# A change to a kernel

A Trainium2 kernel in raw Bass. Each change is traced through the code before it is run; then its result is given, and at the end why.

## The inputs

From the reference program:

~~~python
D_MODEL = 1024
BATCH = 1
SEQ = 1024
DEPTH = 1
HEAD_DIM = 64
POOL_WINDOWS = (2, 4, 8, 16)
POOL_GROUP = 64
POOL_WIDTH = POOL_GROUP * len(POOL_WINDOWS)
ATTN_CONFIGS = ((128, 1), (512, 4), (2048, 16))
HEADS_PER_GROUP = 4
N_ATTN_HEADS = HEADS_PER_GROUP * len(ATTN_CONFIGS)
ATTN_WIDTH = N_ATTN_HEADS * HEAD_DIM
MIX_WIDTH = POOL_WIDTH + ATTN_WIDTH
IN_PROJ_WIDTH = POOL_WIDTH + 3 * ATTN_WIDTH
ATTN_BLOCK = 64
PEER_HEADS = 8
PEER_N_KEYS = 128
PEER_N_EXPERTS = PEER_N_KEYS * PEER_N_KEYS
PEER_HALF = 128
PEER_QUERY_DIM = 2 * PEER_HALF
PEER_TOPK = 16
PEER_CHUNK = 128
RMS_EPS = 1e-6
NEG_INF = -1e30
kernel_name = "hybrid_pool_dilated_alibi_peer_block"
_drawn_inputs = setup_inputs
def setup_inputs(seed: int = 0) -> dict:
    key = jax.random.key(seed)
    ks = jax.random.split(key, 12)
    f32 = jnp.float32
    x = jax.random.normal(ks[0], (BATCH, SEQ, D_MODEL), f32)
    g_mix = 1.0 + 0.02 * jax.random.normal(ks[1], (DEPTH, D_MODEL), f32)
    w_in = jax.random.normal(ks[2], (DEPTH, D_MODEL, IN_PROJ_WIDTH), f32) * D_MODEL ** -0.5
    w_pool = jax.random.normal(ks[3], (DEPTH, len(POOL_WINDOWS), POOL_GROUP, POOL_GROUP), f32) * POOL_GROUP ** -0.5
    pool_scale = 1.0 + 0.02 * jax.random.normal(ks[4], (DEPTH, POOL_WIDTH), f32)
    w_out = jax.random.normal(ks[5], (DEPTH, MIX_WIDTH, D_MODEL), f32) * MIX_WIDTH ** -0.5
    g_ffn = 1.0 + 0.02 * jax.random.normal(ks[6], (DEPTH, D_MODEL), f32)
    w_peer_q = jax.random.normal(ks[7], (DEPTH, D_MODEL, PEER_HEADS * PEER_QUERY_DIM), f32) * D_MODEL ** -0.5
    peer_subkeys = jax.random.normal(ks[8], (DEPTH, PEER_HEADS, 2, PEER_N_KEYS, PEER_HALF), f32) * PEER_HALF ** -0.5
    peer_u = jax.random.normal(ks[9], (DEPTH, PEER_N_EXPERTS, D_MODEL), f32) * D_MODEL ** -0.5
    peer_v = jax.random.normal(ks[10], (DEPTH, PEER_N_EXPERTS, D_MODEL), f32) * PEER_HEADS ** -0.5
    g_final = 1.0 + 0.02 * jax.random.normal(ks[11], (D_MODEL,), f32)
    return {"x": x, "g_mix": g_mix, "w_in": w_in, "w_pool": w_pool, "pool_scale": pool_scale,
            "w_out": w_out, "g_ffn": g_ffn, "w_peer_q": w_peer_q, "peer_subkeys": peer_subkeys,
            "peer_u": peer_u, "peer_v": peer_v, "g_final": g_final}
def setup_inputs(seed=0):
    import zlib
    import numpy as np
    out = dict(_drawn_inputs(seed))
    spreads = {}
    factors = {'g_mix': 3.025, 'pool_scale': 9.841, 'g_final': 7.991, 'g_ffn': 8.0}
    for name, (base, spread) in spreads.items():
        noise = np.random.default_rng([zlib.crc32(name.encode()), seed]).standard_normal(out[name].shape)
        drawn = base * np.exp(spread * noise) if base else spread * noise
        out[name] = __import__('jax').numpy.asarray(drawn.astype(out[name].dtype))
    for name, factor in factors.items():
        out[name] = (out[name] * factor).astype(out[name].dtype)
    return out
~~~

## The kernel

This version passes the check below. Parts that the changes do not touch are left out, as marked.

~~~python
import concourse.bass as bass
from concourse import mybir
from contextlib import ExitStack
F32 = mybir.dt.float32
F32R = mybir.dt.float32r
U32 = mybir.dt.uint32
BF16 = mybir.dt.bfloat16
ALU = mybir.AluOpType
ACT = mybir.ActivationFunctionType
AX = mybir.AxisListType
P = 128
D = 1024
S = 1024
KC = D // P
NT = S // P
HALF = 512
# ... lines 17 to 19 left out
NRES = DIL
SPAN = 64
EPS = 1e-6
PH = 8
TOP = 16
NK = 128
# ... lines 26 to 28 left out
Q_PIECES = 2 * PH
W_OUT0 = IN_PIECES
W_Q0 = W_OUT0 + OUT_PIECES
W_U0 = W_Q0 + Q_PIECES
NGT = 3
DT = NT - NGT
DS = DT * P
# ... lines 36 to 42 stand in the diff
RING = 8
Q_ITEM0 = 12
ITEMS = NK + Q_PIECES
# ... lines 46 to 51 stand in the diff
ROWS_EARLY = 4
ROWS_QUERY = 5
ROWS_TILE = 22
ROWS_Q = 2 * ROWS_EARLY + ROWS_QUERY * Q_PIECES
ROWS_FRONT = ROWS_Q + ROWS_TILE * DT
ROWS_PAIR = 16
ROWS_C = ROWS_FRONT + ROWS_PAIR * PAIRS
ROWS_BODY_C = 7
EARLY = 20
# ... lines 61 to 66 stand in the diff
RA = 5
G_PART = 4
G_PARTS = 4
UNIT = 512
KEPT = 3
FIRST = KEPT + 1
UNITS_G = GT // VJ + GT
N_UNITS = UNITS_G * NG
VT = NGT
# ... lines 76 to 79 left out
AR = 6
# ... lines 81 to 138 left out
def window(g, b):
    if g == 2:
        return b * P, 0, P, [(b, P)]
    per = S // NRES[g] // P
# ... lines 143 to 149 left out
def build(nc, x, g_mix, w_in, w_pool, pool_scale, w_out, g_ffn, w_q, subkeys, u, u_rows, v, g_final,
          ident_c, iota_c, bias01_c, bias2_c, sel_c, edge_c, inv_c, out):
    ctx = ExitStack()
    with ctx:
        base = (nc.sbuf_base + 63) // 64 * 64
        def at(name, kb, shape, dt=F32):
            return nc.alloc_sbuf_tensor_at(name, shape, dt, offset=base + int(kb * 1024))
        def sem(name):
            return ctx.enter_context(nc.semaphore(name))
# ... lines 159 to 163 left out
        w_raw = at("w_raw", 96, [P, 2, 1024])
        w_hi = at("w_hi", 104, [P, 2, 1024], F32R)
        w_lo = at("w_lo", 112, [P, 2, 1024], F32R)
        gain = at("gain", 120, [P, D])
        ident = at("ident", 124, [P, P])
        iota = at("iota", 124.5, [P, P])
# ... lines 170 to 172 left out
        std = at("std", 126.625, [P, 3, NT])
        rstd = at("rstd", 126.75, [P, 3, NT])
        wpool = at("wpool", 127.125, [P, 2, DH])
# ... lines 176 to 181 stand in the diff
        qt = [at(f"qt{s}", 138 + 28 * s, [P, 2, S]) for s in range(2)]
        kt = [at(f"kt{s}", 146 + 28 * s, [P, 2, S]) for s in range(2)]
        vt = [at(f"vt{s}", 154 + 28 * s, [P, 12, 4 * DH]) for s in range(2)]
# ... lines 185 to 187 left out
        PADW = S + 16
        pp = at("pp", 166, [P, 2, PADW])
        pa = at("pa", 174.125, [P, 2, PADW])
        pb_ = at("pb_", 182.25, [P, PADW])
# ... lines 192 to 202 left out
        key_b = at("key_b", 187.5, [P, PH, TOP], BF16)
        delta = at("delta", 187.75, [P, PH, TOP], BF16)
        ranks = at("ranks", 188, [P, 2, TOP], BF16)
        rest_k = at("rest_k", 191, [P, 4, NK])
        rest_c = at("rest_c", 191, [P, PH, CANDS])
        cand = at("cand", 193, [P, PH, CANDS])
        ix1f = at("ix1f", 195, [P, PH, 2, TOP])
        pos = at("pos", 196, [P, 4, PH, TOP], U32)
        posf = at("posf", 198, [P, 4, PH, TOP])
        top2 = at("top2", 200, [P, PH, TOP])
        gsum = at("gsum", 200.5, [P, 2, NT, PH])
        low_b = at("low_b", 202, [P, 3, PH, TOP])
# ... lines 215 to 235 stand in the diff
        v_raw = at("v_raw", 154, [P, VR, D])
        d_row = [at(f"d_row{k}", base, [P, D]) for k, base in enumerate((86, 90, 138, 142, 146, 150, 178, 182))]
        a_raw = at("a_raw", 186, [P, AR, UNIT])
        gain2 = at("gain2", 154, [P, D])
        yo = at("yo", 158, [P, 4, D])
        yg = [at(f"yg{k}", base, [P, D]) for k, base in enumerate((128, 132, 82))]
        bank = [ctx.enter_context(nc.psum_tensor(f"bank{k}", [P, HALF], F32)) for k in range(6)]
        wide = ctx.enter_context(nc.psum_tensor("wide", [P, 2 * HALF], F32))
        bank += [wide[:, 0:HALF], wide[:, HALF:2 * HALF]]
# ... lines 245 to 250 stand in the diff
        stat_pad = sem("stat_pad")
        gain_in = sem("gain_in")
        x_in = [sem(f"x_in{i}") for i in range(NT)]
        sk_in = sem("sk_in")
        raw_in = [sem("raw_in0"), sem("raw_in1")]
        hi_done = sem("hi_done")
        lo_done = sem("lo_done")
# ... lines 258 to 288 left out
        x1_first = sem("x1_first")
        sc_done = sem("sc_done")
        sc_free = sem("sc_free")
# ... lines 292 to 297 stand in the diff
        act_out = [sem("act_out0"), sem("act_out1")]
        rt_done = sem("rt_done")
        rt_ev = sem("rt_ev")
# ... lines 301 to 318 left out
        a_in = [sem(f"a_in{k}") for k in range(AR)]
        g_in = [sem("g_in0"), sem("g_in1")]
        gf_in = sem("gf_in")
# ... lines 322 to 324 left out
        pd_done = sem("pd_done")
# ... lines 326 to 367 left out
        FINAL = [FIRST, *range(DT, NT), KEPT, *range(KEPT)]
        def normed(k, n):
            if k == 0:
# ... lines 371 to 377 stand in the diff
            return 0 if n >= (GROUPS - 1) * UNITS and n % 2 else 4
        def stat_place(kind, g):
            return (2 + kind, g * QT) if g < GROUPS - 1 else (4 + kind, 0)
        LO_BANKS = 2 * NT
        def load_a(queue, n):
            g, j, f = unit(n)
            if n >= AR:
                queue.wait_ge(pd_done, n - AR + 1)
            if f is None:
                queue.dma_start(a_raw[:, n % AR, :], act_d[GT * g + j, :, 0:UNIT]).then_inc(a_in[n % AR], 16)
            else:
                j0 = GT * g + VJ * f
                queue.dma_start(a_raw[:, n % AR, :].rearrange("p (j t) -> p j t", j=VJ),
                                act_d[j0:j0 + VJ, :, FIRST * P:DS].rearrange("j p t -> p j t")
                                ).then_inc(a_in[n % AR], 16)
        def load_g(queue, g, s, q):
            j, b = GT * g + VJ * s, G_PART * q
            if g:
                queue.wait_ge(pd_done, unit_of(g - 1, VJ * s + VJ - 1) + 1)
            queue.dma_start(g_raw[s][:, b:b + G_PART, :], g_d[b:b + G_PART, :, j:j + VJ, :]
                            .rearrange("b p j t -> p b (j t)")).then_inc(g_in[s], 16)
# ... lines 399 to 406 stand in the diff
                if n >= 2:
                    sp.wait_ge(lo_done, n - 1)
                sp.dma_start(w_raw[:, n % 2, :], src).then_inc(raw_in[n % 2], 16)
            for i in range(NT):
# ... lines 411 to 415 left out
                if i == 1:
                    consts = ((ident[:, :], ident_c), (iota[:, :], iota_c),
# ... lines 418 to 421 left out
            for n in range(2, IN_PIECES):
                load_piece(n, win_d[n])
                if n == 2:
                    sp.wait_ge(xt_done, LO_BANKS)
# ... lines 426 to 431 stand in the diff
                    sp.wait_ge(s_done, 2 * 2 * UNITS)
                    sp.dma_start(sel[:, :, :, :], sel_c).then_inc(sel_in, 16)
            sp.wait_ge(mx_lo, 2 * GROUPS * 2 + 4)
            for n, i in enumerate(ORDER):
# ... lines 436 to 438 left out
            for n, i in enumerate(ORDER):
# ... lines 440 to 458 left out
            with sp.Fori(BODY1, B0) as it:
                for s in range(2):
                    sp.wait_ge(lo_done, it * 2 + (W_U0 + s + 1))
                    sp.dma_start(w_raw[:, s, :], u_d[it * 2 + (2 + s - Q_PIECES)]).then_inc(raw_in[s], 16)
                    sp.wait_ge(act_done, it * 4 + 2 * s)
                    sp.dma_start(act_d[it * 2 + (s - 1 - Q_PIECES)], act_st[:, 1 - s, :]).then_inc(act_out[1 - s], 16)
            def store_strip(st):
                sp.wait_ge(gs_done, 8 * st + 8)
                sp.dma_start(g_d[st], g_st[:, st % 2, :, :]).then_inc(g_out[st % 2], 16)
            for t in range(2 * B0, 2 * C0):
# ... lines 469 to 472 left out
                if t == 2 * C0 - 4:
                    sp.wait_ge(xp_done, NGT)
                    for k in range(EARLY_TILES):
                        sp.dma_start(yg[k][:, :], x1_d[DT + k]).then_inc(ye_in, 16)
# ... lines 477 to 491 left out
            sp.wait_ge(row_used, ROW_ITEMS)
            for j in range(VR, GT):
                load_v(j)
            for k in range(EARLY_TILES, NGT):
                sp.dma_start(yg[k][:, :], x1_d[DT + k]).then_inc(yd_in, 16)
# ... lines 497 to 512 left out
            sp.wait_ge(vl_done, NK)
            sp.wait_ge(pd_done, unit_of(NG - 1, VJ - 1) + 1)
# ... lines 515 to 523 left out
        def _(pool):
            def lower(n, dst, hi):
                pool.wait_ge(hi_done, n + 1)
                nc.gpsimd.tensor_tensor(dst, w_raw[:, n % 2, :], hi, ALU.subtract).then_inc(lo_done, 1)
# ... lines 528 to 533 left out
            def lower_u(it, s):
                pool.wait_ge(hi_done, it * 2 + (W_U0 + s + 1))
                nc.gpsimd.tensor_tensor(w_lo[:, s % 2, :], w_raw[:, s % 2, :], w_hi[:, s % 2, :],
                                        ALU.subtract).then_inc(lo_done, 1)
            def gather_u(k):
# ... lines 539 to 547 left out
                else:
                    c = e % EARLY_TILES * P + e // EARLY_TILES
                    nc.gpsimd.indirect_dma_start(u_row[k % RING][:, :], None, v_rows,
                                                 bass.IndirectOffsetOnAxis(ids[:, c:c + 1], 0)
                                                 ).then_inc(row_in[k % RING], 16)
            asked = [0]
            def gathers_u(upto):
                while asked[0] < min(upto, ROW_ITEMS):
                    gather_u(asked[0])
                    asked[0] += 1
            def rows_by(t):
# ... lines 559 to 564 stand in the diff
                    pool.wait_ge(x1_first, 16)
                    pool.wait_ge(x1_out, 16 * (NT - 1))
                    pool.wait_ge(xp_done, 1)
                if t >= GATHER_ITEM:
                    gathers_u(rows_by(t) + 5)
            for n in range(4 * PAIRS):
                if n:
# ... lines 572 to 580 stand in the diff
                    pool.wait_ge(yd_done, k - DR + 1)
                t, c = late_row(k)
                c += t * P
                nc.gpsimd.indirect_dma_start(d_row[k % DR][:, :], None, v_rows,
                                             bass.IndirectOffsetOnAxis(ids[:, c:c + 1], 0)).then_inc(d_in[k % DR], 16)
            pool.wait_ge(row_used, ROW_ITEMS)
# ... lines 587 to 591 left out
        def _(act):
            def upper(n, dst):
                act.wait_ge(raw_in[n % 2], 16 * (n // 2 + 1))
                nc.scalar.activation(dst, w_raw[:, n % 2, :], ACT.Copy).then_inc(hi_done, 1)
# ... lines 596 to 649 left out
            def exps(g, k):
# ... lines 651 to 701 left out
            for k in range(UNITS):
                exps(GROUPS - 1, k)
                if k in (2, 3, 5, 6):
                    n = (2, 3, 5, 6).index(k)
                    act.wait_ge(pool_ev, 4)
                    cols = slice(n % 2 * HALF, (n % 2 + 1) * HALF)
                    nc.scalar.activation(h_hi[:, n // 2, cols], pmix[:, n // 2, cols], ACT.Copy).then_inc(mx_hi, 1)
# ... lines 709 to 716 left out
            nc.scalar.activation(lt[:, 0, :, :], lt[:, 0, :, :], ACT.Exp).then_inc(al_e, 1)
            for n in range(WO_EARLY + 2, OUT_PIECES):
                upper(W_OUT0 + n, wo[n][:, 0, :])
            for n in range(4 * GROUPS):
                act.wait_ge(bc_mul, n + 1)
                cols = slice(n % 2 * HALF, (n % 2 + 1) * HALF)
                nc.scalar.activation(h_hi[:, 2 + n // 2, cols], ot[:, n // 2, cols], ACT.Copy).then_inc(mx_hi, 1)
# ... lines 724 to 744 left out
            def take_item(t):
# ... lines 746 to 753 left out
                for hf in range(2):
                    cols = slice(hf * MH, (hf + 1) * MH)
                    act.wait_ge(m1_done, 2 * t + hf + 1)
# ... lines 757 to 759 left out
            def gelus(it, s):
                act.wait_ge(act_out[s], it * 16 + 16 * (stores_before(2 * BODY1 + s) - BODY1))
                for hf in range(2):
                    act.wait_ge(m1_done, it * 4 + (2 * s + hf + 1))
                    nc.scalar.activation(act_st[:, s, hf * MH:(hf + 1) * MH], bank[2 * s + hf][:, 0:MH],
                                         ACT.Gelu).then_inc(act_done, 1)
            def upper_ahead(it, s):
                act.wait_ge(raw_in[s % 2], it * 16 + 16 * (W_U0 // 2 + 2 + s // 2))
                nc.scalar.activation(w_hi[:, s % 2, :], w_raw[:, s % 2, :], ACT.Copy).then_inc(hi_done, 1)
            def chunk(it, s, ahead=True):
                gelus(it, s)
                if ahead:
                    upper_ahead(it, s)
            act.wait_ge(x1_first, 16)
            act.wait_ge(x1_out, 16 * (NT - 1))
# ... lines 775 to 785 stand in the diff
            def to_strip(m):
                st, n = m // 8, m % 8
                act.wait_ge(gp_done, m + 1)
# ... lines 789 to 793 left out
            def last_gate(m):
                t = 4 * m + 3
                nc.scalar.activation(off_j[:, m % 2, :], iota[:, :], ACT.Square, scale=-1.0,
                                     bias=route_t[:, 1, t:t + 1]).then_inc(off_done, 1)
                act.wait_ge(off_done, m + 1)
                nc.scalar.activation(gate_j[m % 4][:, 3, :], off_j[:, m % 2, :], ACT.Relu,
                                     scale=gate_n[:, t:t + 1], bias=route_t[:, 2, t:t + 1]).then_inc(gk_done, 1)
# ... lines 801 to 812 left out
            def fetch(n):
                if n == 0:
                    for k in range(2):
                        act.wait_ge(g_out[k], 16 * PAIRS)
                    for k in range(2):
                        act.wait_ge(act_out[k], 16 * GT // 2)
                if n % 5 < 2:
                    act.dma_start(v_raw[:, 2 * (n // 5) + n % 5, :], v[2 * (n // 5) + n % 5, :, :]
                                  ).then_inc(v_in[2 * (n // 5) + n % 5], 16)
                if n < AR:
                    load_a(act, n)
# ... lines 824 to 829 stand in the diff
            fetches = AR + 2 * G_PARTS + 1
            chunks = 2 * (ITEM_BODIES - C0)
            for n in range(chunks):
                chunk(C0 + n // 2, n % 2, ahead=n + 2 < chunks)
                if 0 <= n - (chunks - 1 - fetches) < fetches:
                    fetch(n - (chunks - 1 - fetches))
            act.wait_ge(row_used, ROW_ITEMS)
            rest = slice(EARLY_TILES * P, ROWS)
            nc.scalar.activation(uh[:, rest], uh[:, rest], ACT.Gelu).then_inc(uh_act, 1)
            def unit_used(n):
                g, j, f = unit(n)
                if f is None:
                    act.wait_ge(pair_done, GT * g + j + 1)
# ... lines 843 to 851 left out
            def upper_a(n):
                act.wait_ge(pd_done, n + 1)
                nc.scalar.activation(a_hi[:, n % RA, :], prod[:, n % 2, :], ACT.Copy).then_inc(ah_done, 1)
# ... lines 855 to 870 left out
            act.wait_ge(vl_done, NK)
            def final_squares(n):
# ... lines 873 to 875 left out
                elif i == FIRST:
                    act.wait_ge(y4_done, 2 * NG)
                elif i == KEPT:
                    act.wait_ge(y3_done, 2 * NG)
# ... lines 880 to 895 left out
        def _(dve):
# ... lines 897 to 900 left out
            def norm_mean(k, i):
                dve.wait_ge(ss_done, k * NT + i + 1)
                V.tensor_scalar(rstd[:, k, i:i + 1], ss[:, k, i:i + 1], 1.0 / D, EPS, ALU.mult,
                                ALU.add).then_inc(rs_done, 1)
            def norm_apply(k, i, src, dst, done):
                n = k * NT + i
                dve.wait_ge(std_done, n + 1)
                V.reciprocal(rstd[:, k, i:i + 1], std[:, k, i:i + 1]).then_inc(rs_done, 1)
# ... lines 909 to 911 left out
                V.scalar_tensor_tensor(out=dst, in0=src, scalar=rstd[:, k, i:i + 1],
                                       in1=(gain2 if k == 2 else gain)[:, :],
                                       op0=ALU.mult, op1=ALU.mult).then_inc(done, 1)
            def norm_lower(k, i):
                for c in range(2):
                    n = k * LO_BANKS + 2 * i + c
                    dve.wait_ge(hh_done, n + 1)
                    tile = ORDER[i] if k else i
                    cols = slice(tile * P, (tile + 1) * P)
# ... lines 921 to 926 stand in the diff
                norm_apply(0, i, xs[:, i, :], normed(0, i)[:, :], xn_done)
                if i + 1 < NT:
# ... lines 929 to 935 left out
            def step(ins, sem_=pool_st, count=st):
                ins.then_inc(sem_, 1)
# ... lines 938 to 943 stand in the diff
                step(V.tensor_tensor(pb_[:, 0:n1], pp[:, c, 0:n1], pp[:, c, 1:n1 + 1], ALU.add))
                if c == 0:
                    step(V.tensor_tensor(pa[64:128, 0, 0:n2], pb_[64:128, 0:n2], pb_[64:128, 2:n2 + 2], ALU.add))
                    parts = ((0, 64, pb_[0:64, 7:7 + S]), (64, 128, pa[64:128, 0, 6:6 + S]))
                else:
                    step(V.tensor_tensor(pa[:, 1, 0:n2], pb_[:, 0:n2], pb_[:, 2:n2 + 2], ALU.add))
                    step(V.tensor_tensor(pb_[:, 0:n4], pa[:, 1, 0:n4], pa[:, 1, 4:n4 + 4], ALU.add))
                    step(V.tensor_tensor(pa[64:128, 1, 0:n8], pb_[64:128, 0:n8], pb_[64:128, 8:n8 + 8], ALU.add))
                    parts = ((0, 64, pb_[0:64, 4:4 + S]), (64, 128, pa[64:128, 1, 0:S]))
                for a, b, sums in parts:
                    dst = pmix[a:b, c, :]
                    step(V.tensor_scalar(dst, sums, inv[a:b, c:c + 1], None, ALU.mult))
# ... lines 956 to 958 left out
            for c in range(2):
                for hf in range(2):
                    n = 2 * c + hf
                    dve.wait_ge(pool_mm, n + 1)
                    V.tensor_scalar(pmix[:, c, hf * HALF:(hf + 1) * HALF], bank[6 + n % 2][:, :],
                                    pscale[:, c:c + 1], None, ALU.mult).then_inc(pool_ev, 1)
# ... lines 965 to 987 left out
            def attn_out(g, k):
# ... lines 989 to 991 left out
                per = S // NRES[g]
# ... lines 993 to 996 left out
                V.tensor_copy(dst, bank[7][:, 0:P].rearrange("p (r l) -> p r l", l=min(per, P))).then_inc(ot_ev, 1)
# ... lines 998 to 1003 left out
            for n in range(GROUPS * UNITS + 2):
# ... lines 1005 to 1017 left out
                if 0 <= m - 8 < 4:
                    m -= 8
                    cols = slice(m % 2 * HALF, (m % 2 + 1) * HALF)
                    dve.wait_ge(mx_hi, m + 1)
                    V.tensor_tensor(h_lo[:, m // 2, cols], pmix[:, m // 2, cols], h_hi[:, m // 2, cols],
                                    ALU.subtract).then_inc(mx_lo, 1)
# ... lines 1024 to 1047 left out
            for n in range(4 * GROUPS):
                cols = slice(n % 2 * HALF, (n % 2 + 1) * HALF)
                dve.wait_ge(bc_done, n + 1)
                V.tensor_tensor(ot[:, n // 2, cols], ot[:, n // 2, cols], bank[n % 4][:, :],
                                ALU.mult).then_inc(bc_mul, 1)
            for n in range(4 * GROUPS):
                cols = slice(n % 2 * HALF, (n % 2 + 1) * HALF)
                dve.wait_ge(mx_hi, 4 + n + 1)
                V.tensor_tensor(h_lo[:, 2 + n // 2, cols], ot[:, n // 2, cols], h_hi[:, 2 + n // 2, cols],
                                ALU.subtract).then_inc(mx_lo, 1)
            dve.wait_ge(gain_in, 32)
            for n, i in enumerate(ORDER):
# ... lines 1060 to 1062 left out
                for hf in range(2):
                    m = 2 * n + hf
                    dve.wait_ge(op_done, m + 1)
                    cols = slice(hf * HALF, (hf + 1) * HALF)
                    V.tensor_tensor(xs[:, i, cols], bank[m % 4 if n else 6 + hf][:, :], xs[:, i, cols],
                                    ALU.add).then_inc(x1_done, 1)
# ... lines 1069 to 1073 left out
            def group(instructions):
                for ins in instructions:
                    ins.then_inc(r_st, 1)
                    rs[0] += 1
                dve.wait_ge(r_st, rs[0])
# ... lines 1079 to 1097 left out
            V.tensor_copy(wide[:, :], xn[DT % 3][:, :]).then_inc(xp_done, 1)
# ... lines 1099 to 1104 left out
            used = [0]
            def dot_row():
                n = used[0]
                k, e = row_item(n)
                used[0] = n + 1
                dve.wait_ge(row_in[n % RING], 16 * (n // RING + 1))
                if e is not None:
                    early_row(n, e)
                    return
                if k % P == 0:
                    dve.wait_ge(xp_done, k // P + 1)
                V.tensor_tensor_reduce(u_row[n % RING][:, :], wide[:, :], u_row[n % RING][:, :], 1.0, 0.0, ALU.mult,
                                       ALU.add, uh[:, k:k + 1]).then_inc(row_used, 1)
                if (k + 1) % P == 0 and k + 1 < ROWS:
                    dve.wait_ge(row_used, n + 1)
                    V.tensor_copy(wide[:, :], xn[(DT + (k + 1) // P) % 3][:, :]).then_inc(xp_done, 1)
            def early_row(n, e):
# ... lines 1122 to 1128 left out
                V.scalar_tensor_tensor(out=yg[t][:, :], in0=u_row[n % RING][:, :], scalar=uh[:, c:c + 1],
                                       in1=yg[t][:, :], op0=ALU.mult, op1=ALU.add).then_inc(row_used, 1)
            def gate_rows(t0, t1):
                dve.wait_ge(uh_act, 1 if t0 == 0 else 2)
                V.tensor_tensor(uh[:, t0 * P:t1 * P].rearrange("p (t k) -> p t k", k=P),
                                uh[:, t0 * P:t1 * P].rearrange("p (t k) -> p t k", k=P), gate_g[:, t0:t1, :],
                                ALU.mult).then_inc(uh_gate, 1)
            def best_pairs(t, rows=0):
                one, two = top1[:, t, :, 0, :], top1[:, t, :, 1, :]
# ... lines 1138 to 1149 left out
                V.tensor_tensor(route[:, 2, t, :].rearrange("p (h k) -> p h k", h=PH), top2[:, :, :],
                                top2[:, :, 0:1].broadcast_to([P, PH, TOP]), ALU.subtract).then_inc(g_ask, 1)
                group([V.max_index(pos[:, 0, h, 0:8], top2[:, h, 0:8], cand[:, h, :]) for h in range(PH)]
                      + [V.max_index(pos[:, 0, h, 8:16], top2[:, h, 8:16], rest_c[:, h, :]) for h in range(PH)])
            def pair_keys(t, rows=0):
# ... lines 1155 to 1162 left out
                group([V.scalar_tensor_tensor(out=low_b[:, k, :, :], in0=posf[:, 0, :, :], scalar=float(end),
                                              in1=posf[:, 1 + k, :, :], op0=ALU.is_lt, op1=ALU.mult)
                       for k, end in enumerate((CUT3, CUT2, CUT1))])
                group([V.tensor_tensor(low_b[:, 0, :, :], low_b[:, 0, :, :], low_b[:, 1, :, :], ALU.add)])
                group([V.tensor_tensor(place[:, 1, :, :], low_b[:, 0, :, :], low_b[:, 2, :, :], ALU.add)])
                for half, test, keys in ((0, ALU.is_ge, delta[:, :, :]), (1, ALU.is_equal, key_b[:, :, :])):
                    for r in range(rows if half else 0):
                        dot_row()
                    group([V.tensor_tensor(eq[:, :, :, :], place[:, half, :, :].unsqueeze(3).broadcast_to(shape),
                                           ranks[:, half, :].unsqueeze(1).unsqueeze(1).broadcast_to(shape), test)])
                    group([V.tensor_tensor(eq[:, :, :, :], eq[:, :, :, :],
                                           keys.unsqueeze(2).broadcast_to(shape), ALU.mult)])
                    group([V.tensor_reduce(route[:, half, t, :].rearrange("p (h k) -> p h k", h=PH),
# ... lines 1176 to 1181 stand in the diff
                cols = slice(t * P, (t + 1) * P)
                group([V.scalar_tensor_tensor(out=idf[:, cols], in0=route[:, 1, DT + t, :], scalar=float(NK),
                                              in1=route[:, 0, DT + t, :], op0=ALU.mult, op1=ALU.add)])
                V.tensor_copy(ids[:, cols], idf[:, cols]).then_inc(ids_done, 1)
                for r in range(ROWS_EARLY if t else 0):
                    dot_row()
            for hp in range(Q_PIECES):
                for q in range(2):
                    top_keys(Q_PIECES + 2 * hp + q, hp, bank[4 + q], range(TT[0] * q, TT[0] * q + TT[q]))
# ... lines 1191 to 1220 stand in the diff
                if m >= 4:
                    dve.wait_ge(gp_done, m - 3)
                V.tensor_tensor(is_i[m % 4][:, :, :], iota[:, :].unsqueeze(1).broadcast_to([P, 4, P]),
                                route_t[:, 0, t:t + 4].unsqueeze(2).broadcast_to([P, 4, P]),
                                ALU.is_equal).then_inc(oh_done, 1)
                for k in range(3):
# ... lines 1227 to 1238 stand in the diff
            def gated(n):
                g, j, f = unit(n)
                dve.wait_ge(a_in[n % AR], 16 * (n // AR + 1))
# ... lines 1242 to 1244 left out
                if f is None:
                    if j % VJ == 0:
                        dve.wait_ge(g_in[j // VJ], 16 * G_PARTS * (g + 1))
                    V.tensor_tensor(prod[:, n % 2, :].rearrange("p (b t) -> p b t", t=TW),
                                    a_raw[:, n % AR, :].rearrange("p (b t) -> p b t", t=TW),
                                    g_raw[j // VJ][:, :, j % VJ * TW:(j % VJ + 1) * TW], ALU.mult).then_inc(pd_done, 1)
# ... lines 1251 to 1260 stand in the diff
                                ALU.subtract).then_inc(al_done, 1)
            def add_first(g):
                dve.wait_ge(first_done, 2 * g + 2)
                for c in range(2):
                    cols = slice(c * HALF, (c + 1) * HALF)
                    if g:
                        dve.wait_ge(y4_done, 2 * g - 1 + c)
                    V.tensor_tensor(y[FIRST][:, cols], y[FIRST][:, cols], bank[6 + c][:, :],
                                    ALU.add).then_inc(y4_done, 1)
            def add_turn(g):
                dve.wait_ge(turn_done, g + 1)
                for c in range(2):
                    cols = slice(c * HALF, (c + 1) * HALF)
                    if g:
                        dve.wait_ge(y3_done, 2 * g - 1 + c)
                    V.tensor_tensor(y[KEPT][:, cols], y[KEPT][:, cols], bank[6 + c][:, :], ALU.add).then_inc(y3_done, 1)
            def add_kept(q):
                dve.wait_ge(kept_done, q + 1)
                for c in range(2):
                    cols = slice(c * HALF, (c + 1) * HALF)
                    V.tensor_tensor(y[q][:, cols], y[q][:, cols], bank[2 * q + c][:, :], ALU.add).then_inc(yk_done, 1)
            def add_row(k):
# ... lines 1283 to 1287 left out
                V.scalar_tensor_tensor(out=yg[t][:, :], in0=d_row[k % DR][:, :], scalar=uh[:, c:c + 1],
                                       in1=yg[t][:, :], op0=ALU.mult, op1=ALU.add).then_inc(yd_done, 1)
            def lower_v(g, j):
                n = GT * g + j
                dve.wait_ge(vh_done, n + 1)
                V.tensor_tensor(v_lo[:, j, :], v_raw[:, n % VR, :], v_hi[:, j, :], ALU.subtract).then_inc(vl_done, 1)
            gated(0)
            for n in range(N_UNITS):
# ... lines 1296 to 1311 left out
                for k in range(rows_added(n), rows_added(n + 1)):
                    if k == 0:
                        dve.wait_ge(uh_gate, 2)
                        dve.wait_ge(yd_in, 16 * (NGT - EARLY_TILES))
                        dve.wait_ge(row_used, ROW_ITEMS)
# ... lines 1317 to 1331 left out
        def _(pe):
# ... lines 1333 to 1370 left out
            pe.wait_ge(lo_done, 1)
# ... lines 1372 to 1375 left out
            pe.wait_ge(lo_done, 2)
# ... lines 1377 to 1381 left out
            def project(n):
                pe.wait_ge(lo_done, n + 1)
# ... lines 1384 to 1388 left out
            def project_half(n, h):
                pe.wait_ge(lo_done, n + 1)
# ... lines 1391 to 1400 left out
            def project_v(g, m):
                n, c, hf = 6 + 6 * g, m % 2, m // 2
                b = pj[0]
                pe.wait_ge(pj_free, b - 3)
                for k in range(KC):
                    if k % 4 == 0:
                        pe.wait_ge(lo_done, n + 1 + k // 4)
# ... lines 1408 to 1474 left out
            for c in range(2):
                pe.wait_ge(pool_st, pool_steps[c])
                for hf in range(2):
                    if c:
                        pe.wait_ge(pool_ev, hf + 1)
# ... lines 1480 to 1485 left out
            def turn_stats(kind, g):
                per, steps = S // NRES[g], S // NRES[g] // 4
# ... lines 1488 to 1491 left out
                for b in range(NT):
                    t0 = b * P % per
# ... lines 1494 to 1527 left out
            for k in range(2):
                pe.wait_ge(mx_lo, 2 * k + 2)
                pe.wait_ge(lo_done, W_OUT0 + k + 1)
# ... lines 1531 to 1545 left out
            for i in range(NT):
# ... lines 1547 to 1551 left out
                for k in range(2 if i == 0 else 0, KC):
                    if i == 0:
                        pe.wait_ge(mx_lo, 2 * k + 2)
                        pe.wait_ge(lo_done, W_OUT0 + k + 1)
# ... lines 1556 to 1567 left out
            def project_gathered(hp):
                n, b = W_Q0 + hp, pj[0]
                pe.wait_ge(lo_done, n + 1)
# ... lines 1571 to 1601 left out
            def chunk(it, s, first, between=None):
                pe.wait_ge(lo_done, it * 2 + (W_U0 + s + 1))
                if first:
                    pe.wait_ge(pj_free, PJ_ALL)
                else:
                    pe.wait_ge(act_done, it * 4 + (2 * s - 2))
                s %= 2
                both_halves(w_hi[:, s, :], w_lo[:, s, :], [bank[2 * s], bank[2 * s + 1]], m1_done, MH, between)
            for t in range(2 * BODY1):
                chunk(0, t, t < 2)
                hp = query_of(t - 1)
                if hp is not None:
                    pe.wait_ge(act_done, 2 * t)
                    for q in range(2):
                        pe.wait_ge(sc_free, Q_PIECES + 2 * (hp - 1) + q + 1 if hp else Q_PIECES)
                        key_scores(Q_PIECES + 2 * hp + q, hp, bank[4 + q], TT[0] * q, TT[q])
            with pe.Fori(BODY1, B0) as it:
                for s in range(2):
                    chunk(it, s, False)
            pe.wait_ge(route_done, 1)
# ... lines 1622 to 1629 stand in the diff
                pe.wait_ge(oh_done, it * 16 + (8 * s2 + n + 1))
                pe.wait_ge(gj_done, it * 16 + (8 * s2 + n + 1))
                pe.wait_ge(gk_done, it * 16 + (8 * s2 + n + 1))
                if not (first and n < 2):
                    pe.wait_ge(gs_done, it * 16 + (8 * s2 + n - 1))
                for k in range(4):
                    ins = pe.matmul(bank[4 + n % 2][:, k * NK:(k + 1) * NK], is_i[n % 4][:, k, :],
                                    gate_j[n % 4][:, k, :], start=True, stop=True)
                ins.then_inc(gp_done, 1)
            def strip(it, s2, first):
# ... lines 1640 to 1661 left out
            def first_pass(g, like):
                for j in range(GT):
# ... lines 1664 to 1666 left out
                    pe.wait_ge(vl_done, g * GT + (j + 1))
# ... lines 1668 to 1670 left out
            def kept_tiles(g, like, j, tiles=range(KEPT), done=None):
                n = unit_of(like, j)
                pe.wait_ge(al_done, g * UNITS_G + (n - UNITS_G * like + 1))
                pe.wait_ge(vl_done, g * GT + (j + 1))
# ... lines 1675 to 1682 left out
            def group(g, like):
                order = PAIR_ORDER
                if like == 0:
                    for j in range(2):
                        kept_tiles(g, like, j)
                    order = (("k", 2), *(step for step in PAIR_ORDER if step not in (("k", 0), ("k", 1), ("k", 2))))
                first_pass(g, like)
                for n, (kind, j) in enumerate(order):
                    last = j not in [m for _, m in order[n + 1:]]
                    if kind == "t":
                        turn_tile(g, like, j, turn_done if j == GT - 1 else pair_done if last else None)
                    elif like < NG - 1 or j < LAST_KEPT:
                        kept_tiles(g, like, j, done=pair_done if last else None)
            pe.wait_ge(act_done, 2 * ITEMS)
            pe.wait_ge(gs_done, 16 * PAIRS)
            pe.wait_ge(row_used, ROW_ITEMS)
# ... lines 1699 to 1705 left out
def kernel(x, g_mix, w_in, w_pool, pool_scale, w_out, g_ffn, w_peer_q, peer_subkeys, peer_u, peer_v, g_final):
# ... lines 1707 to 1712 left out
    def cols(c0):
# ... lines 1714 to 1723 left out
    ins = {
        "x": arr(x),
        "g_mix": arr(g_mix),
        "w_in": np.stack(pieces),
        "w_pool": arr(np.asarray(w_pool)[0].reshape(2, 2 * DH, DH).transpose(1, 0, 2)),
        "pool_scale": arr(np.asarray(pool_scale)[0].reshape(2, P).T),
# ... lines 1730 to 1768 left out
~~~

## The check

Each version is built for the chip and then run in the instruction-level simulator with its race detector on. The run must end, and the outputs must be finite and agree with the reference within bounds. A version can fail by a data race, a semaphore race, a deadlock, NaN or inf, wrong values, a read of memory that it has not written, or a refusal by the build. The simulator fills memory that was never written with NaN and refuses most reads of bytes that still belong to an earlier tile.

## Change 1, to the kernel above

~~~diff
--- before.py
+++ after.py
@@ -36,7 +36,9 @@
 MH = DS // 2
 TT = (3, DT - 3)
 TW = 32
-STRIPS = DS // TW
+SCAT = DT - 1
+RT = (SCAT // 2, SCAT // 2)
+STRIPS = SCAT * P // TW
 PAIRS = STRIPS // 2
 BODIES = NK // 2
 ROWS = NGT * P
@@ -46,6 +48,7 @@
 ITEM_BODIES = ITEMS // 2
 BODY1 = (Q_ITEM0 + 2 * Q_PIECES) // 2
 GATHER_ITEM = 8
+EXP_BODY_S = 26
 EXP_BODY = 39
 B0 = 42
 C0 = B0 + STRIPS
@@ -61,6 +64,10 @@
 EARLY_TILES = 2
 ROW_ITEMS = ROWS + EARLY_TILES * EARLY
 ORDER = (0, 1, 2, 3, 5, 6, 7, 4)
+DENSE_ORDER = (SCAT, *range(SCAT))
+STRIP_SCAT = 2
+C_SCAT = 3
+ZERO_STEPS = 8
 GT = 8
 NG = NK // GT
 VJ = 4
@@ -176,6 +183,8 @@
         pscale = at("pscale", 127.625, [P, 2])
         edge = at("edge", 127.6875, [P, 2, 16])
         inv = at("inv", 127.8125, [P, 2])
+        row_no = at("row_no", 127.84375, [P, 1])
+        zeros = at("zeros", 206, [P, 2 * P])
         xn = [at(f"xn{k}", base, [P, D]) for k, base in enumerate((128, 132, 138))]
         bias01 = at("bias01", 128, [P, 8, 2 * P])
         bias2 = at("bias2", 136, [P, 4, P])
@@ -215,21 +224,22 @@
         act_st = at("act_st", 64, [P, 2, DS])
         route = at("route", 70, [P, 3, NT, P])
         gate_g = at("gate_g", 94, [P, NGT, P])
+        cell = at("cell", 95.5, [P, P], U32)
         ids = at("ids", 136, [P, ROWS], U32)
         uh = at("uh", 125, [P, ROWS])
         idf = at("idf", 206, [P, ROWS])
         u_row = [at(f"u_row{k}", base, [P, D]) for k, base in enumerate((138, 142, 146, 150, 82, 86, 90, 120))]
         g_st = at("g_st", 154, [P, 2, NK, TW])
-        route_t = at("route_t", 186, [P, 3, DS])
+        route_t = at("route_t", 186, [P, 3, SCAT * P])
         is_i = [at(f"is_i{k}", base, [P, 4, P]) for k, base in enumerate((198, 200, 70, 72))]
         gate_j = [at(f"gate_j{k}", base, [P, 4, P]) for k, base in enumerate((202, 204, 74, 76))]
-        gate_n = at("gate_n", 193.5, [P, DS])
+        gate_n = at("gate_n", 193.5, [P, SCAT * P])
         off_j = at("off_j", 196, [P, 2, P])
         v_hi = at("v_hi", 0, [P, GT, D], F32R)
         v_lo = at("v_lo", 32, [P, GT, D], F32R)
         y = [at(f"y{i}", base, [P, D]) for i, base in enumerate((198, 202, 174, 64, 120))]
         g_raw = [at(f"g_raw{s}", base, [P, UNIT // TW, VJ * TW]) for s, base in enumerate((198, 70))]
-        g_first = at("g_first", 78, [P, P // TW, GT * TW])
+        g_first = at("g_first", 78, [P, GT, P])
         a_hi = at("a_hi", 96, [P, RA, UNIT], F32R)
         a_lo = at("a_lo", 106, [P, RA, UNIT], F32R)
         prod = at("prod", 116, [P, 2, UNIT])
@@ -245,6 +255,8 @@
         act_d = nc.dram_tensor("act_d", [NK, P, DS], F32).ap()
         g_d = nc.dram_tensor("g_d", [STRIPS, P, NK, TW], F32).ap()
         x1_d = nc.dram_tensor("x1_d", [NT, P, D], F32).ap()
+        g4_d = nc.dram_tensor("g4_d", [NG, P, GT, P], F32).ap()
+        g4_cells = g4_d.rearrange("g p j t -> (g p j t)").unsqueeze(1)
         cst_in = sem("cst_in")
         bias_in = sem("bias_in")
         sel_in = sem("sel_in")
@@ -292,6 +304,11 @@
         r_st = sem("r_st")
         g_e = sem("g_e")
         g_ask = sem("g_ask")
+        row_set = sem("row_set")
+        zero_set = sem("zero_set")
+        zero_out = sem("zero_out")
+        cell_done = sem("cell_done")
+        cell_out = sem("cell_out")
         route_done = sem("route_done")
         m1_done = sem("m1_done")
         act_done = sem("act_done")
@@ -371,7 +388,7 @@
                 return xn[n % 2][:, :]
             return xn[(n + 1) % 3][:, :] if n < NT - 1 else xs[:, 0, :]
         def half_width(h):
-            return TT[h % 2] * P
+            return RT[h % 2] * P
         ROW_AT = [n * ROWS_PAIR // 4 for n in range(4 * PAIRS + 1)]
         AL_LESS, AL_ALL = 4, 12
         def score_bank(n):
@@ -399,8 +416,7 @@
         def load_first(queue, g):
             if g:
                 queue.wait_ge(pd_done, first_of(g - 1, 1) + 1)
-            queue.dma_start(g_first[:, :, :], g_d[UNIT // TW:STRIPS, :, GT * g:GT * g + GT, :]
-                            .rearrange("b p j t -> p b (j t)")).then_inc(gf_in, 16)
+            queue.dma_start(g_first[:, :, :], g4_d[g]).then_inc(gf_in, 16)
         @block.sync
         def _(sp):
             def load_piece(n, src):
@@ -426,6 +442,13 @@
                     sp.dma_start(bias01[:, :, :], bias01_c).then_inc(bias_in, 16)
                     sp.dma_start(bias2[:, :, :], bias2_c).then_inc(bias_in, 16)
                     sp.dma_start(gain[:, :], bcast_row(g_ffn)).then_inc(gain_in, 16)
+                if 8 <= n < 8 + ZERO_STEPS:
+                    if n == 8:
+                        sp.wait_ge(zero_set, 1)
+                    per = NG // ZERO_STEPS
+                    for g in range(per * (n - 8), per * (n - 7)):
+                        sp.dma_start(g4_d[g].rearrange("p (a j) t -> p a (j t)", j=2),
+                                     zeros[:, :].unsqueeze(1).broadcast_to([P, GT // 2, 2 * P])).then_inc(zero_out, 16)
             for n in range(OUT_PIECES):
                 load_piece(W_OUT0 + n, wout_d[n])
                 if n == 1:
@@ -559,6 +582,21 @@
                 if t < 2 * BODY1:
                     return min(max(2 * (t - Q_ITEM0), 0), 2 * ROWS_EARLY) + ROWS_QUERY * max(t - Q_ITEM0 - 2, 0) // 2
                 return ROWS_Q + (ROWS_FRONT - ROWS_Q) * (t - 2 * BODY1) // (2 * B0 - 2 * BODY1)
+            scattered = [0]
+            def scatter_gates(count):
+                for k in range(scattered[0], min(scattered[0] + count, P)):
+                    if k == 0:
+                        pool.wait_ge(zero_out, 16 * NG)
+                        pool.wait_ge(cell_done, 1)
+                    elif k % TOP == 0:
+                        pool.wait_ge(cell_out, 16 * k)
+                    nc.gpsimd.indirect_dma_start(g4_cells, bass.IndirectOffsetOnAxis(cell[:, k:k + 1], 0),
+                                                 route[:, 2, SCAT, k:k + 1], None,
+                                                 compute_op=ALU.add if k >= TOP else ALU.bypass
+                                                 ).then_inc(cell_out, 16)
+                    scattered[0] = k + 1
+                    if (k + 1) % TOP == 0:
+                        break
             for t in range(2 * B0):
                 lower_u(0, t)
                 if t == GATHER_ITEM:
@@ -572,9 +610,12 @@
                     pool.wait_ge(gj_done, 4 * n + 1)
                 lower_u(B0 + n // 2, n % 2)
                 gathers_u(ROWS_FRONT + RING + ROW_AT[n + 1])
+                scatter_gates(STRIP_SCAT)
             for n in range(2 * (ITEM_BODIES - C0)):
-                lower_u(C0 + n // 2, n % 2)
+                pool.wait_ge(hi_done, W_U0 + 2 * C0 + n + 1)
                 gathers_u(ROWS_C + RING - 2 + (n + 1) * ROWS_BODY_C // 2)
+                scatter_gates(C_SCAT)
+            assert scattered[0] == P
             gathers_u(ROW_ITEMS)
             def gather_d(k):
                 if k >= DR:
@@ -775,11 +816,16 @@
             for t in range(2 * BODY1):
                 take_item(t)
                 upper_ahead(0, t)
-            with act.Fori(BODY1, EXP_BODY) as it:
+            with act.Fori(BODY1, EXP_BODY_S) as it:
+                for s in range(2):
+                    chunk(it, s)
+            act.wait_ge(g_ask, NGT + 1)
+            nc.scalar.activation(route[:, 2, SCAT:NT, :], route[:, 2, SCAT:NT, :], ACT.Exp).then_inc(g_e, 1)
+            with act.Fori(EXP_BODY_S, EXP_BODY) as it:
                 for s in range(2):
                     chunk(it, s)
             act.wait_ge(g_ask, NT)
-            nc.scalar.activation(route[:, 2, :, :], route[:, 2, :, :], ACT.Exp).then_inc(g_e, 1)
+            nc.scalar.activation(route[:, 2, 0:SCAT, :], route[:, 2, 0:SCAT, :], ACT.Exp).then_inc(g_e, 1)
             with act.Fori(EXP_BODY, B0) as it:
                 for s in range(2):
                     chunk(it, s)
@@ -824,6 +870,7 @@
                 elif n < AR + G_PARTS:
                     load_g(act, 0, 0, n - AR)
                 elif n == AR + G_PARTS:
+                    act.wait_ge(cell_out, 16 * P)
                     load_first(act, 0)
                 else:
                     load_g(act, 0, 1, n - AR - G_PARTS - 1)
@@ -921,6 +968,7 @@
                     V.tensor_tensor(h_lo[:, 4 * c:4 * c + 4, cols],
                                     bank[(4 if k else 0) + (2 * i + c) % 4][:, :].rearrange("p (k t) -> p k t", k=4),
                                     h_hi[:, 4 * c:4 * c + 4, cols], ALU.subtract).then_inc(hl_done, 1)
+            V.memset(zeros[:, :], 0.0).then_inc(zero_set, 1)
             dve.wait_ge(gain_in, 16)
             norm_mean(0, 0)
             for i in range(NT):
@@ -938,6 +986,9 @@
                 count[0] += 1
                 dve.wait_ge(sem_, count[0])
             dve.wait_ge(cst_in, 16 * 6)
+            V.tensor_tensor_reduce(pb_[:, 0:P], ident[:, :], iota[:, :], 1.0, 0.0, ALU.mult, ALU.add,
+                                   row_no[:, 0:1]).then_inc(row_set, 1)
+            dve.wait_ge(row_set, 1)
             for c in range(2):
                 dve.wait_ge(pj_free, 3 + c)
                 n1, n2, n4, n8 = PADW - 1, PADW - 3, PADW - 7, PADW - 15
@@ -1176,6 +1227,7 @@
                                            eq[:, :, :, :], AX.X, ALU.add)])
             dve.wait_ge(x1_first, 16)
             dve.wait_ge(x1_out, 16 * (NT - 1))
+            dve.wait_ge(zero_out, 16 * NG)
             for t in range(NGT):
                 best_pairs(DT + t)
                 pair_keys(DT + t)
@@ -1191,30 +1243,44 @@
                     for r in range((ROWS_QUERY + 1 - q) // 2):
                         dot_row()
             assert used[0] == ROWS_Q
-            for t in range(DT):
+            def gates_of(t0, t1, exps):
+                dve.wait_ge(g_e, exps)
+                gate = route[:, 2, t0:t1, :].rearrange("p t (h k) -> p t h k", h=PH)
+                group([V.tensor_reduce(gsum[:, 0, t0:t1, :], gate, AX.X, ALU.add)])
+                group([V.reciprocal(gsum[:, 1, t0:t1, :], gsum[:, 0, t0:t1, :])])
+                return V.tensor_tensor(gate, gate, gsum[:, 1, t0:t1, :].unsqueeze(3)
+                                       .broadcast_to([P, t1 - t0, PH, TOP]), ALU.mult)
+            def gate_cells():
+                one, two = route[:, 0, SCAT, :], route[:, 1, SCAT, :]
+                a, b = idf[:, 0:P], idf[:, P:2 * P]
+                group([gates_of(SCAT, NT, 1),
+                       V.tensor_copy(cell[:, :], two),
+                       V.scalar_tensor_tensor(out=a, in0=one, scalar=float(GT), in1=two, op0=ALU.mult, op1=ALU.add)])
+                group([V.tensor_scalar(cell[:, :], cell[:, :], NK - GT, None, ALU.bitwise_and),
+                       V.tensor_scalar(a, a, float(P), row_no[:, 0:1], ALU.mult, ALU.add),
+                       V.tensor_copy(gate_g[:, :, :], route[:, 2, DT:NT, :])])
+                group([V.tensor_copy(b, cell[:, :])])
+                group([V.scalar_tensor_tensor(out=a, in0=b, scalar=float(P * P - P), in1=a, op0=ALU.mult, op1=ALU.add)])
+                V.tensor_copy(cell[:, :], a).then_inc(cell_done, 1)
+            for n, t in enumerate(DENSE_ORDER):
                 best_pairs(t, ROWS_TILE // 4)
                 for r in range(ROWS_TILE // 2 - ROWS_TILE // 4):
                     dot_row()
                 pair_keys(t, ROWS_TILE // 4)
-                for r in range(ROWS_TILE // 2 - ROWS_TILE // 4 if t + 1 < DT else 0):
+                if n == 1:
+                    gate_cells()
+                for r in range(ROWS_TILE // 2 - ROWS_TILE // 4 if n + 1 < DT else 0):
                     dot_row()
-            dve.wait_ge(g_e, 1)
-            gate = route[:, 2, :, :].rearrange("p t (h k) -> p t h k", h=PH)
-            group([V.tensor_reduce(gsum[:, 0, :, :], gate, AX.X, ALU.add)])
-            group([V.reciprocal(gsum[:, 1, :, :], gsum[:, 0, :, :])])
-            V.tensor_tensor(gate, gate, gsum[:, 1, :, :].unsqueeze(3).broadcast_to([P, NT, PH, TOP]),
-                            ALU.mult).then_inc(route_done, 1)
+            gates_of(0, SCAT, 2).then_inc(route_done, 1)
             while used[0] < ROWS_FRONT:
                 dot_row()
-            dve.wait_ge(route_done, 1)
-            group([V.tensor_copy(gate_g[:, :, :], route[:, 2, DT:NT, :])])
             for n in range(6):
                 dve.wait_ge(rt_done, n + 1)
-                V.tensor_copy(route_t[:, n // 2, n % 2 * TT[0] * P:n % 2 * TT[0] * P + half_width(n)],
+                V.tensor_copy(route_t[:, n // 2, n % 2 * RT[0] * P:n % 2 * RT[0] * P + half_width(n)],
                               bank[4 + n % 2][:, 0:half_width(n)]).then_inc(rt_ev, 1)
             dve.wait_ge(rt_ev, 6)
             for hf in range(2):
-                cols = slice(hf * TT[0] * P, hf * TT[0] * P + half_width(hf))
+                cols = slice(hf * RT[0] * P, hf * RT[0] * P + half_width(hf))
                 V.tensor_scalar(gate_n[:, cols], route_t[:, 2, cols], -1.0, None, ALU.mult).then_inc(rt_ev, 1)
             def one_hots(m):
                 t = 4 * m
@@ -1227,12 +1293,20 @@
                     ins = V.tensor_scalar(gate_j[m % 4][:, k, :], iota[:, :], route_t[:, 1, t + k:t + k + 1],
                                           route_t[:, 2, t + k:t + k + 1], ALU.is_equal, ALU.mult)
                 ins.then_inc(gj_done, 1)
+            def lower_u(t):
+                dve.wait_ge(hi_done, W_U0 + t + 1)
+                V.tensor_tensor(w_lo[:, t % 2, :], w_raw[:, t % 2, :], w_hi[:, t % 2, :],
+                                ALU.subtract).then_inc(lo_done, 1)
             for m in range(16 * PAIRS):
                 one_hots(m)
                 for r in range(ROW_AT[m // 4 + 1] - ROW_AT[m // 4] if m % 4 == 0 else 0):
                     dot_row()
             assert used[0] == ROWS_C
             early_items = [n for n in range(ROW_ITEMS) if row_item(n)[0] is None]
+            for n in range(2 * (ITEM_BODIES - C0)):
+                lower_u(2 * C0 + n)
+                while used[0] < min(ROWS_C + (n + 1) * ROWS_BODY_C // 2, ROW_ITEMS):
+                    dot_row()
             while used[0] < ROW_ITEMS:
                 dot_row()
             dve.wait_ge(m1_done, 2 * ITEMS)
@@ -1251,10 +1325,9 @@
                 else:
                     if f == 0:
                         dve.wait_ge(gf_in, 16 * (g + 1))
-                    V.tensor_tensor(prod[:, n % 2, :].rearrange("p (j b t) -> p j b t", j=VJ, t=TW),
-                                    a_raw[:, n % AR, :].rearrange("p (j b t) -> p j b t", j=VJ, t=TW),
-                                    g_first[:, :, f * VJ * TW:(f + 1) * VJ * TW]
-                                    .rearrange("p b (j t) -> p j b t", t=TW), ALU.mult).then_inc(pd_done, 1)
+                    V.tensor_tensor(prod[:, n % 2, :].rearrange("p (j t) -> p j t", j=VJ),
+                                    a_raw[:, n % AR, :].rearrange("p (j t) -> p j t", j=VJ),
+                                    g_first[:, f * VJ:(f + 1) * VJ, :], ALU.mult).then_inc(pd_done, 1)
             def lower_a(n):
                 dve.wait_ge(ah_done, n + 1)
                 V.tensor_tensor(a_lo[:, n % RA, :], prod[:, n % 2, :], a_hi[:, n % RA, :],
@@ -1622,8 +1695,8 @@
             for n in range(6):
                 if n >= 2:
                     pe.wait_ge(rt_ev, n - 1)
-                for q in range(TT[n % 2]):
-                    ins = pe.transpose(bank[4 + n % 2][:, q * P:(q + 1) * P], route[:, n // 2, TT[0] * (n % 2) + q, :],
+                for q in range(RT[n % 2]):
+                    ins = pe.transpose(bank[4 + n % 2][:, q * P:(q + 1) * P], route[:, n // 2, RT[0] * (n % 2) + q, :],
                                        ident[:, :])
                 ins.then_inc(rt_done, 1)
             def gates(it, s2, n, first):
~~~

### Trace

1. Hunks in order.
- Constants: SCAT=4, RT=(2,2), STRIPS 20 to 16, so PAIRS=8 and C0=42+16=58. EXP_BODY_S=26, DENSE_ORDER=(4,0,1,2,3).
- SBUF: `row_no` 127.84375, `zeros` 206, `cell` 95.5; `route_t` and `gate_n` shrink; `g_first` becomes [P,GT,P].
- DRAM `g4_d`, its view `g4_cells`, and five semaphores.
- `half_width` and `load_first` change.
- SP: zero-fill of `g4_d` at n=8..15.
- Pool: `scatter_gates`; Pool no longer lowers items from 2*C0 on.
- ACT: Exp split in two; a `cell_out` wait before `load_first`.
- DVE: memset, `row_no`, `zero_out` wait, `gates_of`, `gate_cells`, dense order, RT copies, a DVE `lower_u` that increments `lo_done`, and a new `gated` layout.
- PE: transposes by RT.

2. Space. `inv` is 8 bytes from 127.8125, ending at 127.8203; `row_no` starts at 127.84375 and stays below `xn0` at 128. `gate_g` is 1.5 KiB, 94 to 95.5; `cell` is 512 bytes and ends at 96, where `w_raw` starts. `zeros` occupies 206 to 207 and overlaps `idf` at 206. Could `idf` be written while the fill still reads zeros? `dve.wait_ge(zero_out, 16 * NG)` stands before the first `pair_keys(DT + t)` and its `idf` write. All 16 DMAs are covered by 256. Any other early tenants of 206 would be in left-out lines.

3. Zero fill. per=2, n=8..15 gives g=0..15. There are 20 projection columns of 128, so a loop reaching n=15 is consistent with the input shapes; the constant itself is left out. Each source is [P,4,256] with a repeated dimension, matching [P,4,(2*128)]; the destination names each element once.

4. `row_no`. The sum of `ident`*`iota` on partition p is p, and it is waited through `row_set`. Its scratch is `pb_`, now written before `pj_free`. The printed overlaps, `vt1` at 182, `g_st` from 154 to 186 and `d_row` at 182, belong to later phases; the remaining early layout is not printed. `cst_in` at 96 precedes the constants' read.

5. Cell index. Strips put route 0 on partitions (`is_i`) and route 1 on the NK axis (`gate_j`). The cell wanted is g*131072 + one*1024 + (two-8g)*128 + token. The code forms (8*one+two)*128+row_no, then adds (two&120)*(16384-128) = 8g*16256 = 131072g-1024g. These agree. The maximum is below 2^21, exact in fp32. Each dependent step follows a separate `group`, which waits on `r_st`.

6. Scatter. Within one DMA the token differs on every partition, so no destination repeats. Within k=0..15 one head's pairs are distinct for a token. At k=16, 32, ... `pool.wait_ge(cell_out, 16 * k)` demands every earlier increment in full, so accumulates of different heads never overlap; the Trainium skill (DMA: Bandwidth & Descriptors) says a write landing inside another accumulate is lost. Pool issues the accumulate, which suits SWDGE. The first sixteen bypass writes follow `zero_out` at 256.

7. Count. 32 strip calls at 2 give 64. The remaining four batches of 16 need six calls each at 3, giving 24 of 28 calls. The assertion holds. Can ACT's wait for 2048 deadlock? There are 28 chunks and 15 fetches, so fetch(10) comes after chunk 22. By then `hi_done` covers item 24, and Pool call 23 needs item 23. Rows at call n reach ROWS_C+6+3.5(n+1), and ring reuse asks only for rows DVE uses by its trip n. It closes.

8. Lifetimes. `route` is 70 to 82; `route[:,2,SCAT]` is 80 to 80.5. `gate_j[3]` ends at 78. `g_first` at 78 overwrites it, after `act.wait_ge(cell_out, 16 * P)`. Later `load_first` calls wait on `pd_done`, which follows `gf_in` and therefore the scatters. The new `gate_g` time lies after `x1_out` and `x1_first`.

9. Exps. `g_ask` reaches 4 after tiles 5, 6, 7 and 4, exactly tiles 4..7 of `SCAT:NT`. At body 26 Pool may gather up to 117 rows, while DVE needs at most about 93 by then. `gate_cells` waits `g_e` 1, and ACT's route to body 26 asks for ring space to about row 101, below DVE's 126. The second pair, 8 and 2, works the same way.

10. Lowering handoff. Pool's last is n=31 of `range(4 * PAIRS)`, item 2*42+31=115, on `lo_done`. DVE's first is item 116, on the same semaphore. The data slots differ, w_lo 1 and 0. For slot 0, `hi_done` for 116 follows `gelus` of 114, hence PE's reads of it. The bytes are safe.

11. Is DVE's increment for 116 ordered after Pool's for 115? DVE waits `hi_done` for 116. ACT's upper of 116 follows `gelus` of item 114 and `raw_in`; SP loaded 116 after `lo_done` for item 114. Neither names 115.

12. Could the rows order it? DVE needs rows 0..325 before `assert used[0] == ROWS_C` (198+128=326). Pool's request at n is 198+8+4(n+1). At n=29 that is 326, already enough. Pool's lowering of 115 stands at n=31, so `row_in` gives no order. Pool also waits `gj_done` 125 there, an order from DVE to Pool, the wrong direction.

13. Could gates order it? `one_hots(127)` waits `gp_done` 124, gate n=3 of the last strip's eight. The strip's interleaving with chunks is left out; if gates 0..3 accompany item 114, PE has not yet waited for 115. DVE's new loop prints no wait on `lo_done`. PE's `chunk` waits `lo_done` for `W_U0+116` before item 115, and DVE's increment for 116 could supply that count with Pool's still missing. PE would then read w_lo slot 1 unfinished. The Trainium skill (The Big Picture) has each engine on its own stream, synchronising only through semaphores.

14. Timing. After `gj_done` 125 DVE still has four rows and three one-hot steps, so Pool would usually finish first. That is no order, only luck.

15. Rest. The RT copies cover 256+256 columns, equal to SCAT*P, and the `gated` layout j,t matches both `load_a` and `g4_d`. The scatter's 2M-row view and the integer `bitwise_and` are the less certain build points. The forecast puts first the unordered change of producer on `lo_done`, a semaphore race around items 115 and 116; a pass remains possible if the hidden strip order closes it.

Verdict before the run: it fails with a semaphore race (chance of passing: 35 in 100).

### Result

The version failed with a semaphore race.

~~~text
SemaphoreRace: DVE (I-12185) increments semaphore 117:lo_done from 160 to 161 and is not ordered after SP (I-679)'s wait for it >= 160, which can be met by Pool (I-3270) (incremented it to 160) and also by this update: on hardware the wait may pass after either.
~~~

## Trying a fix

Steps 11 to 13 found it: DVE's lowering of item 116 takes `lo_done` from 160 to 161, unordered after Pool's increment to 160 for item 115, which SP's wait counts. DVE must wait for 160 before its first increment; that one wait also covers PE's waits.

~~~diff
--- before.py
+++ after.py
@@ -1304,4 +1304,5 @@
             assert used[0] == ROWS_C
             early_items = [n for n in range(ROW_ITEMS) if row_item(n)[0] is None]
+            dve.wait_ge(lo_done, W_U0 + 2 * C0)
             for n in range(2 * (ITEM_BODIES - C0)):
                 lower_u(2 * C0 + n)
~~~

`W_U0 + 2 * C0` is 44 + 116 = 160, Pool's last count, so every DVE increment now follows all those of Pool. Pool's `n = 31` needs `gj_done` 125, already given, and no row beyond those DVE has used, so no cycle appears. The remaining risk is a fault hidden so far, in the scatter into `g4_cells` or in the early gates. Chance of passing: 80 in 100.

The patched version passed the check.

The run confirms that `dve.wait_ge(lo_done, W_U0 + 2 * C0)` before DVE's lowering loop closes the race, with no deadlock; a chip run was not made. It is a cure: the order it adds is the one that was missing. DVE keeps lowering items 116 on, and the scatter stays. Given up is only the overlap of DVE's first lowering with Pool's last. The same wait could stand inside `lower_u(t)`, guarded for the first item.

## Why change 1 failed

An increment that a wait for at least a count did not count is safe if it is ordered after that wait, or after the increments that the wait counted. DVE's increment for item 116 had neither order. Before the change one engine, Pool, made all these increments in its program order, which gave the second order. A chip can be harmed (not run): the Trainium skill's Big Picture page has engines synchronise only through semaphores, so SP could overwrite `w_raw` slot 1 or PE read an unfinished `w_lo`.

The trace in hindsight. The forecast was right, and steps 11 to 13 decided it. Step 13 named PE's wait; the message names SP's, which step 13 did not follow. By the pattern of the printed `Fori` that is likely the wait before item 117 is loaded over `w_raw` slot 1, so that slot was missed. Step 13 rested in part on the left-out strip interleaving, and step 14's "usually finish first" on a guess. Step 10's "The bytes are safe" holds only for slot 0, which it had traced: DVE's early increment can release SP's or PE's wait while Pool still works on slot 1. The patched version keeps the scatter view, the `bitwise_and`, the scatter batches and the reuse of 206, so the build and the simulator accept them, and it keeps the new producer as well.

To carry over. When a change moves the producer of a counting semaphore from one engine to another, check at the handoff, for each wait on any engine that does not count the new engine's first increment, that this increment is ordered after that wait or after the increments that the wait counts. One wait of the new producer for the old producer's final count gives the second order for all of them at once.
